# A change to a kernel

A Trainium2 kernel in Tile. Each change is traced through the code before it is run; then its result is given, and at the end why.

## The inputs

From the reference program:

~~~python
D_MODEL = 1024
BATCH = 1
SEQ = 2048
DEPTH = 1
GRID_W = 64
CTX_LEN = 256
N_BRANCH = 4
BRANCH_W = D_MODEL // N_BRANCH
HEAD_DIM = 64
N_HEADS = BRANCH_W // HEAD_DIM
FOURIER_GROUPS = N_HEADS
CHUNK = 64
CONV_K = 5
SSD_STATE = 64
SSD_GROUPS = 2
N_EXPERTS = 16
EXPERT_FF = 1024
EC_CAPACITY_FACTOR = 2
DEEPNORM_ALPHA = (2.0 * DEPTH) ** 0.25
DEEPNORM_BETA = (8.0 * DEPTH) ** -0.25
NORM_EPS = 1e-6
IN_SPLITS = (
    ("a_q", BRANCH_W), ("a_f_fwd", BRANCH_W), ("a_f_bwd", BRANCH_W), ("a_v", BRANCH_W), ("a_g", BRANCH_W),
    ("b_qkv", 3 * BRANCH_W), ("b_g", BRANCH_W), ("b_a", 2 * N_HEADS), ("b_beta", 2 * N_HEADS),
    ("c_u", BRANCH_W),
    ("d_xbc", BRANCH_W + 2 * SSD_GROUPS * SSD_STATE), ("d_z", BRANCH_W), ("d_dt", 2 * N_HEADS),
)
IN_COLS = sum(s for _, s in IN_SPLITS)
kernel_name = "hybrid_bidir_diffusion_trunk"
_first_inputs = setup_inputs
_narrow_inputs = setup_inputs
~~~

The reference program's inputs, by name, type and shape:

~~~text
x: float32 [1, 2048, 1024]
c: float32 [1, 1024]
ctx: float32 [1, 256, 1024]
c_ctx: float32 [1024]
ada_w: float32 [1, 1024, 6144]
ada_b: float32 [1, 6144]
w_in: float32 [1, 1024, 3352]
hgrn_lb_logits: float32 [2, 1, 256]
hgrn_norm_w: float32 [1, 256]
gdn_conv_w: float32 [1, 5, 768]
gdn_a_log: float32 [1, 2, 4]
gdn_dt_bias: float32 [1, 2, 4]
gdn_norm_w: float32 [1, 256]
ssd_conv_w: float32 [1, 5, 512]
ssd_conv_b: float32 [1, 512]
ssd_a_log: float32 [1, 2, 4]
ssd_dt_bias: float32 [1, 2, 4]
ssd_d: float32 [1, 4]
ssd_norm_w: float32 [1, 256]
w_gate: float32 [1, 4, 1024, 1024]
b_gate: float32 [1, 4, 1024]
w_branch: float32 [1, 4, 256, 1024]
w_out: float32 [1, 1024, 1024]
ln1_g: float32 [1, 1024]
ln1_b: float32 [1, 1024]
w_router: float32 [1, 1024, 16]
w_ff_gate: float32 [1, 16, 1024, 1024]
w_ff_up: float32 [1, 16, 1024, 1024]
w_ff_down: float32 [1, 16, 1024, 1024]
ln2_g: float32 [1, 1024]
ln2_b: float32 [1, 1024]
~~~

## The kernel

This version passes the check below. Parts that the changes do not touch are left out, as marked.

~~~python
import math
from contextlib import nullcontext, ExitStack, contextmanager
import numpy as np
import concourse.bass as bass
import concourse.tile as tile
from concourse import mybir
F32 = mybir.dt.float32
F32R = mybir.dt.float32r
BF16 = mybir.dt.bfloat16
I32 = mybir.dt.int32
U16, U32 = mybir.dt.uint16, mybir.dt.uint32
AF = mybir.ActivationFunctionType
OP = mybir.AluOpType
# ... lines 14 to 37 left out
class Kernel:
# ... lines 39 to 121 left out
    def ada_mods(self):
        nc = self.nc
        acc = [self.big() for _ in range(3)]
# ... lines 125 to 146 left out
        for g in (1, 0):
            nc.vector.tensor_tensor(self.mod1[:, g], pv[:, g], self.adb[:, g, :, None].to_broadcast([128, NB, 2]), op=OP.add)
    def rsqrt(self, pool, var, n, scale=1.0, eps=EPS):
        nc = self.nc
        v, rs, t = [pool.tile([128, 72], F32, name="nw" + c, bufs=1)[:, :n] for c in "vrt"]
        if isinstance(eps, float):
            nc.vector.tensor_scalar(v, var, scale, eps, op0=OP.mult, op1=OP.add)
        else:
            nc.vector.scalar_tensor_tensor(v, var, scale, eps, op0=OP.mult, op1=OP.add)
        nc.vector.tensor_scalar(t.bitcast(I32), v.bitcast(I32), 1, None, op0=OP.logical_shift_right)
        nc.vector.tensor_scalar(rs.bitcast(I32), t.bitcast(I32), -1.0, float(0x5f375a00), op0=OP.mult, op1=OP.add)
        for _ in range(3):
# ... lines 159 to 162 left out
    def head_sums(self, sq, blocks, ind):
        nc = self.nc
        nh = ind.shape[1]
        n = sum(m for _, m in blocks[0]) // 128
# ... lines 167 to 176 left out
    def head_rs(self, pool, sq, blocks, scale, ind, eps=EPS):
        ps = self.head_sums(sq, blocks, ind)
        return self.rsqrt(pool, ps, ps.shape[1], scale, eps).rearrange("p (t h) -> p t h", h=ind.shape[1])
# ... lines 180 to 192 left out
    def head_parts(self, pool, rs):
        nc = self.nc
        shape = [128, 2, 8, 2]
        rs = rs.to_broadcast([128, 16, 2]).rearrange("p (g t) h -> p g t h", g=2)
# ... lines 197 to 208 left out
    def head_bc(self, r, t, n):
        ps = self.mx()
        s = slice(t // 8 * 64, t // 8 * 64 + 64)
# ... lines 212 to 232 left out
    def rstd(self, pool, mv, eps=EPS):
# ... lines 234 to 237 left out
        nc.scalar.activation(t, mv[:, 0, 1:], AF.Sqrt, bias=self.eps if eps == EPS else self.eps2)
# ... lines 239 to 252 left out
    def ln1_norm(self, pool, er, xs, eng):
        nc = self.nc
        if er is not None:
# ... lines 256 to 259 left out
        for i, x in enumerate(xs):
            if i % 2:
                nc.gpsimd.tensor_scalar(x, x, rs[:, i:i + 1], nm[:, i:i + 1], op0=OP.mult, op1=OP.add)
            else:
                nc.scalar.activation(x, x, AF.Identity, scale=rs[:, i:i + 1], bias=nm[:, i:i + 1])
    def ln1_out(self, ns, dst, s):
        nc = self.nc
        m = 128 * len(ns)
        for b in range(NB):
# ... lines 269 to 273 left out
            else:
                nc.scalar.activation(ps, ps, AF.Identity, scale=self.mod1[:, 1, b, s:s + 1], bias=self.mod1[:, 0, b, s:s + 1])
# ... lines 276 to 283 left out
    def load_w(self, pieces, src, stride, n, zpool=None, eng=None, q=None, pool=None, early=False):
        nc = self.nc
        if n > 128:
            p = zpool()
            hi, lo = [p.tile([128, NB, n], F32R, name="zp", bufs=2) for _ in range(2)]
# ... lines 289 to 327 left out
    def conv_block(self, pool, w, ctx, wname, wcol, bias, out, row, sums=None, tok=None):
# ... lines 329 to 345 left out
        def post():
            kw = {}
            if bias is not None:
                cb = pool.tile([128, 1], F32, name="cb", bufs=2)
                nc.sync.dma_start(cb, ap(self.a[bias], wcol, [[1, 128], [1, 1]]), allow_slow_non_contiguous=True)
                kw["bias"] = cb
# ... lines 352 to 364 left out
            if sums == "q":
# ... lines 366 to 369 left out
                ps = self.head_sums(sq, [[(o, n) for o, _, n in spans]], self.hind)
                nc.vector.tensor_scalar(self.ssq[:, :, row // 64:row // 64 + 2], ps.rearrange("p (t h) -> p t h", h=2),
                                        64 * EPS, 64 * EPS * EPS, op0=OP.mult, op1=OP.add)
            for o, t, n in spans:
                z = zp[:, o:o + n]
                if tok is not None:
                    self.to_tokens(z, n, tok, t, row, sums)
                if rows is not None:
# ... lines 378 to 388 left out
    def project_plan(self, zpool):
# ... lines 390 to 394 left out
        for h in range(H):
            def fn(ps, t0, n, h=h):
# ... lines 397 to 399 left out
                nc.scalar.activation(f[:, :n], ps[:, :n], AF.Sigmoid, scale=-1.0)
# ... lines 401 to 408 left out
        def conv(nm, b, ctx, wname, wcol, bias, out, row, **kw):
            blocks.append(([(COL[nm] + 128 * b, 128)],
                           lambda w: self.conv_block(zpool(), w, ctx, wname, wcol, bias, out, row, **kw)))
# ... lines 412 to 432 left out
    def project_load(self, i, zpool=None, pool=None):
        pieces = self.blocks[i][0]
        late = i >= self.first
        return self.load_w(pieces, self.a["w_in"], IN_COLS, sum(w for _, w in pieces), zpool,
                           eng=self.nc.gpsimd if late else None, q=self.nc.scalar if late else None, pool=pool)
    def project(self, zpool, close, ws):
# ... lines 439 to 444 left out
        for i in range(3, len(blocks)):
# ... lines 446 to 454 left out
            if post is not None:
# ... lines 456 to 462 left out
    def bounds(self):
# ... lines 464 to 472 left out
        nc.scalar.activation(lg, lg, AF.Exp)
# ... lines 474 to 506 left out
    def stage_z(self, hap):
# ... lines 508 to 515 left out
        def xset(j):
            if j == 0:
                return [lnp.tile([128, D], F32, name="lnx", bufs=4) for _ in range(4)]
# ... lines 519 to 561 left out
        for i, (src, t0, nt, pos, j) in enumerate(plan):
# ... lines 563 to 573 left out
    def bc_row(self, pool, name, off, n, dst=None):
        t = dst if dst is not None else pool.tile([128, n], F32, name="b_" + name)
        self.nc.sync.dma_start(t, ap(self.a[name], off, [[0, 128], [1, n]]))
        return t
    def masks(self, p):
        nc = self.nc
        self.tri = {}
# ... lines 581 to 584 left out
        for k, op in enumerate((OP.is_ge, OP.is_le, OP.is_lt, OP.is_gt)):
# ... lines 586 to 589 left out
            self.tri[128, k], self.tri[64, k] = t, u
    def softplus(self, pool, x, out, shape):
# ... lines 592 to 594 left out
        nc.scalar.activation(e, e, AF.Exp, scale=-1.0)
# ... lines 596 to 612 left out
    def decays(self, pool):
# ... lines 614 to 619 left out
        nc.scalar.activation(par[:, 2:], par[:, 2:], AF.Exp)
        x = pool.tile([128, NT, 16], F32, name="dx_")
        for i, c in ((0, 0), (1, 16)):
            nc.vector.tensor_add(x[:, :, 8 * i:8 * i + 8], tok[:, :, c:c + 8],
                                 par[:, i][:, None, :].to_broadcast([128, NT, 8]))
# ... lines 625 to 629 left out
        nc.vector.tensor_tensor(bv, bv, self.rkk[:, :, None, :].to_broadcast([128, NT, 2, 4]), op=OP.mult)
# ... lines 631 to 633 left out
        for i in range(2):
            nc.vector.scalar_tensor_tensor(la[:, :, 8 * i:8 * i + 8], sp[:, :, 8 * i:8 * i + 8], -1.0,
                                           par[:, 2 + i][:, None, :].to_broadcast([128, NT, 8]),
                                           op0=OP.mult, op1=OP.mult)
        q = pool.tile([128, NT, 32], F32, name="dq")
        for i, c in ((0, 64), (1, 128)):
# ... lines 640 to 642 left out
            for d in range(2):
                src = la[:, :, 8 * i + 4 * d:8 * i + 4 * d + 4]
                nc.tensor.matmul(psg[:, d * n:(d + 1) * n], self.tri[c, d], src, start=True, stop=True)
                nc.tensor.matmul(psr[:, d * n:(d + 1) * n], self.tri[c, 2 + d], src, start=True, stop=True)
            pg = psg[:, :2 * n].rearrange("p (d t h) -> p t d h", d=2, h=4)
            pr = psr[:, :2 * n].rearrange("p (d t h) -> p t d h", d=2, h=4)
            G = q[:, :, 16 * i:16 * i + 8].rearrange("p t (d h) -> p t d h", d=2)
            E = q[:, :, 16 * i + 8:16 * i + 16].rearrange("p t (d h) -> p t d h", d=2)
            for d in range(2):
                nc.vector.tensor_copy(G[:, :, d], pg[:, :, d])
                nc.scalar.activation(E[:, :, d], pg[:, :, d], AF.Exp)
            er = sk[:, 1] if i else self.const([128, NT, 8], F32, "eR")
            for d in range(2):
                nc.scalar.activation(er.rearrange("p t (d h) -> p t d h", d=2)[:, :, d], pr[:, :, d], AF.Exp)
            if i:
                nc.vector.tensor_copy(sk[:, 2], q[:, :, 16:24])
            else:
                gt = self.const([128, NT, 16], F32, "G")
                nc.vector.tensor_copy(gt, q[:, :, :16])
                self.G, self.eG, self.eR = gt[:, :, :8], gt[:, :, 8:], er
# ... lines 663 to 671 left out
        nc.scalar.activation(self.gl64, pst[:, :2 * n].rearrange("p (a t c) -> p a t c", a=2, c=8), AF.Exp)
        nc.scalar.activation(sk[:, 3], pst[:, 2 * n:3 * n].rearrange("p (t c) -> p t c", c=8), AF.Exp)
# ... lines 674 to 701 left out
    def hgrn(self, p):
# ... lines 703 to 708 left out
        fw, bw = slice(0, 64), slice(64, 128)
# ... lines 710 to 716 left out
        for h in range(H):
# ... lines 718 to 726 left out
            for (t0, n) in [(0, CTX)] + [(CTX + 512 * i, 512) for i in range(4)]:
# ... lines 728 to 750 left out
                while s < 64:
# ... lines 752 to 755 left out
                    def fac(r, t):
                        return Pv[r, :, t][:, :, None].to_broadcast([64, nb, s])
                    if lat:
                        for r, t in ((fw, 1), (bw, 0)):
                            nc.scalar.activation(half(qz[s], r, t), half(q, r, t), AF.Copy)
                        nc.vector.copy_predicated(at, self.lev[s][:, None, :].to_broadcast([128, m, 64]),
# ... lines 762 to 776 left out
                c0 = t0 // 64
# ... lines 778 to 781 left out
                for r, sl in ((fw, c0), (bw, c0 - 2 if lat else nl + 2 + c0)):
# ... lines 783 to 791 left out
            r = slice(64 * (h % 2), 64 * (h % 2) + 64)
# ... lines 793 to 804 left out
    def finish(self, p, o, b, norm, gate, out, eps=EPS):
# ... lines 806 to 810 left out
        def sq(_, c, n):
# ... lines 812 to 816 left out
        for g in range(4):
            s = slice(g * 512, g * 512 + 512)
# ... lines 819 to 842 left out
    def to_tokens(self, src, n, name, t0, row, sums=None):
# ... lines 844 to 850 left out
        if sums == "v":
            D4 = [128, m, 2, 64]
            nc.vector.tensor_tensor(u[:, :n].rearrange("p (m h x) -> p m h x", m=m, h=2),
                                    ps[:, :n].rearrange("p (m h x) -> p m h x", m=m, h=2),
                                    heads[:, :, :, None].to_broadcast(D4), op=OP.mult)
# ... lines 856 to 872 left out
    def bc_time(self, t, row, t0, n, r, rep):
        self.nc.sync.dma_start(t[r].rearrange("p (m x) -> p m x", x=128),
                               ap(self.dram("grow", (32, TOT)), row // 2 * 2 * TOT + 2 * t0 + row % 2 * 128,
                                  [[0, rep], [256, n // 128], [1, 128]]))
    NP = TOT // 128
    def gdn_heads(self, p):
        nc, G = self.nc, 6
# ... lines 880 to 885 left out
        B4 = [128, G, 2, 64]
        def tl(name, bufs):
            return p.tile(B4, F32, name=name, bufs=bufs)
        def bc(m):
            return m[:, None, None, :].to_broadcast(B4)
        for b in range(2):
            for g in range(0, self.NP, G):
                mp = slice(g, g + G)
                t0, n = 128 * g, 128 * G
                ml = max(CTX // 128 - g, 0)
                l0 = t0 + 128 * ml - CTX
                nq = G - ml
# ... lines 898 to 901 left out
                kt = p.tile([128, G, 128], F32, name="gkt", bufs=1)
                nc.sync.dma_start(kt, ap(self.dram("gK", (TOT, W)), t0 * W + 128 * b, [[W, 128], [128 * W, G], [1, 128]]))
                def col(t, d):
                    c = 4 * d + 2 * b
                    return t[:, mp, c:c + 2][:, :, :, None].to_broadcast(B4)
                gb = []
                for d in range(2):
                    t = tl("gG", 3)
                    for a in range(2):
                        nc.sync.dma_start(t[64 * a:64 * a + 64].rearrange("p m h i -> p (m h) i"),
                                          ap(grow, (4 * d + 2 * b) * TOT + 2 * t0 + 64 * a, [[0, 64], [128, 2 * G], [1, 64]]))
                    nc.vector.tensor_tensor(t, t, col(self.G, d), op=OP.subtract)
                    gb.append(t)
                E = gb[0]
                nc.vector.tensor_tensor(E, E, gb[1], op=OP.min)
                nc.scalar.activation(E, E, AF.Exp)
# ... lines 918 to 921 left out
                nc.vector.tensor_mul(bs, bs, E)
                A = tl("gA", 4)
                for i in range(2):
                    r = slice(64 * i, 64 * i + 64)
                    ps = self.mx()
                    for j in range(2 * G):
# ... lines 928 to 930 left out
                    nc.vector.tensor_mul(A[:, :, i], ps[:, :64 * G].rearrange("p (m i) -> p m i", i=64), bs[:, :, i])
                for a in range(2):
                    for q in range(2):
                        r = slice(64 * a + 32 * q, 64 * a + 32 * q + 32)
                        nc.sync.dma_start(ap(gA, (144 * b + 8 * g + 2 * a + q) * 1024, [[32, 32], [4096, 2 * G], [1, 32]]),
                                          A[r].rearrange("p m h i -> p (m h) i")[:, :, 32 * q:32 * q + 32])
                nc.gpsimd.tensor_tensor(A, A, bc(self.tm["od"]), op=OP.mult)
                nc.sync.dma_start(ap(gAo, g * W + 128 * b, [[self.NP * W, 128], [W, G], [1, 128]]),
                                  A.rearrange("p m h i -> p m (h i)"))
                Z = tl("gZ", 1)
                for i in range(2):
                    r = slice(64 * i, 64 * i + 64)
                    ps = self.mx()
                    for j in range(2 * ml, 2 * G):
# ... lines 945 to 947 left out
                    nc.vector.tensor_mul(Z[:, ml:, i], ps[:, 64 * ml:64 * G].rearrange("p (m i) -> p m i", i=64), E[:, ml:, i])
                for d, mk in ((0, "ge"), (1, "le")):
# ... lines 950 to 956 left out
                    for i in range(2):
                        r = slice(64 * i, 64 * i + 64)
                        self.bc_time(gq[:, 128 * ml:], 8 + 4 * d + 2 * b + i, CTX + l0, 128 * nq, r, 64)
                    nc.vector.tensor_mul(gq[:, 128 * ml:], gq[:, 128 * ml:], qT[:, 128 * ml:])
                    for i in range(2):
                        r = slice(64 * i, 64 * i + 64)
# ... lines 963 to 966 left out
                    for a in range(2):
                        nc.sync.dma_start(ap(kh, (d * 36 + 2 * g + a) * 16384 + 128 * b, [[256, 64], [32768, G], [1, 128]]),
                                          K[64 * a:64 * a + 64].rearrange("p m h x -> p m (h x)"))
    def gdn_invert(self, p):
# ... lines 971 to 976 left out
        parts = [slice(0, 48), slice(64, 112)]
# ... lines 978 to 987 left out
        for s in range(1, 32):
            t = 32 - s
            for u, rows, cols, row in ((0, slice(0, t), slice(t, 32), t), (1, slice(s, 32), slice(0, s), s - 1)):
                Xv = X[:, u].rearrange("p k (j i) -> p k j i", i=32)
                tmp = p.tile([112, 3, 256], F32, name="iT", bufs=2)[:, :, :t * s].rearrange("p k (r c) -> p k r c", c=s)
                nc.vector.tensor_tensor(tmp, Av[:, :, rows, row:row + 1].to_broadcast([112, 3, t, s]),
                                        Xv[:, :, row:row + 1, cols].to_broadcast([112, 3, t, s]), op=OP.mult)
# ... lines 995 to 1005 left out
    def gdn_merge(self, p):
        nc, NP, G = self.nc, self.NP, 6
# ... lines 1008 to 1010 left out
        B4 = [128, G, 2, 64]
# ... lines 1012 to 1015 left out
        for b in range(2):
            for g in range(0, NP, G):
                def load(t, src, k, a, q):
                    r = slice(64 * a + 32 * q, 64 * a + 32 * q + 32)
                    nc.sync.dma_start(t[r].rearrange("p m h i -> p (m h) i")[:, :, 32 * q:32 * q + 32],
                                      ap(src, (288 * k + 144 * b + 8 * g + 2 * a + q) * 1024, [[32, 32], [4096, 2 * G], [1, 32]]))
# ... lines 1022 to 1028 left out
                nc.sync.dma_start(Ao.rearrange("p m h i -> p m (h i)"),
                                  ap(gAo, g * W + 128 * b, [[NP * W, 128], [W, G], [1, 128]]))
                kt = p.tile(B4, F32, name="gk4", bufs=1)
                nc.sync.dma_start(kt.rearrange("p m h x -> p m (h x)"),
                                  ap(self.dram("gK", (TOT, W)), 128 * g * W + 128 * b, [[W, 128], [128 * W, G], [1, 128]]))
                Q = p.tile(B4, F32, name="gQ4", bufs=1)
                def pairs(i, lhs, rhs):
                    ps = self.mx()
                    for m in range(G):
                        for a in range(2):
                            r = slice(64 * a, 64 * a + 64)
                            nc.tensor.matmul(ps[r, m * 64:m * 64 + 64], lhs[r, m, i], rhs[r, m, i], start=True, stop=True)
                    return ps[:, :64 * G].rearrange("p (m i) -> p m i", i=64)
                for i in range(2):
                    nc.scalar.activation(Q[:, :, i], pairs(i, Ao, blk["D"]), AF.Copy)
                for i in range(2):
                    ps = pairs(i, Q, blk["R"])
                    for a in range(2):
                        r0 = slice(64 * a, 64 * a + 32)
                        r1 = slice(64 * a + 32, 64 * a + 64)
                        nc.scalar.activation(blk["F"][r0, :, i, 32:], ps[r0, :, 32:], AF.Copy, scale=-1.0)
                        nc.scalar.activation(blk["B"][r1, :, i, :32], ps[r1, :, :32], AF.Copy, scale=-1.0)
                Ks = []
                for d in range(2):
                    K = p.tile(B4, F32, name=f"gK4{d}", bufs=1)
                    c = 4 * d + 2 * b
                    nc.gpsimd.tensor_tensor(K, kt, self.eG[:, g:g + G, c:c + 2][:, :, :, None].to_broadcast(B4),
                                            op=OP.mult)
                    Ks.append(K)
                Wt = p.tile([128, G, 2, 2, 64], F32, name="gW4", bufs=1)
                rows = [slice(64, 128), slice(0, 64)]
                for i in range(2):
                    for a in range(2):
                        r = slice(64 * a, 64 * a + 64)
                        ps = self.mx()
                        for m in range(G):
# ... lines 1065 to 1067 left out
                        nc.scalar.activation(Wt[:, :, a, i], ps[:, :64 * G].rearrange("p (m i) -> p m i", i=64), AF.Copy,
                                             scale=-1.0)
                for d, n in ((0, "F"), (1, "B")):
                    ro = (d * 36 + 2 * g) * 32768 + 128 * b
                    for a in range(2):
                        nc.sync.dma_start(ap(gL, ro + a * 32768 + 64 * d * 256, [[256, 64], [65536, G], [1, 128]]),
                                          blk[n][64 * a:64 * a + 64].rearrange("p m h i -> p m (h i)"))
                    nc.sync.dma_start(ap(gL, ro + 64 * (1 - d) * 256, [[256, 64], [32768, 2 * G], [1, 128]]),
                                      Wt[rows[d]].rearrange("p m a h i -> p (m a) (h i)"))
    def gdn_chain(self, p, fp):
# ... lines 1078 to 1081 left out
        U, S = [slice(0, 64), slice(64, 128)], [slice(64, 128), slice(0, 64)]
# ... lines 1083 to 1100 left out
        for s in range(36):
# ... lines 1102 to 1107 left out
            ps = self.mx()
            for h in range(H):
                for d in range(2):
                    nc.tensor.matmul(ps[U[d], h * 64:h * 64 + 64], lw[d][:, h], X[d][:, h], start=True, stop=True)
            for d, c in enumerate(cs):
                nc.vector.tensor_tensor(X[d][U[d]], rows4(ps[U[d], :256]),
                                        bU[U[d], c // 2, c % 2][:, :, None].to_broadcast([64, 4, 64]), op=OP.mult)
            old = list(X)
            if not last:
                kt = p.tile([128, 4, 64], F32, name="gKt", bufs=2)
                for d, c in enumerate(cs):
                    nc.sync.dma_start(kt[U[d]], ap(kh, (d * 36 + c) * 16384, [[256, 64], [64, 4], [1, 64]]))
                    X[d] = newX(d, order[d][s + 1])
                    nc.vector.tensor_tensor(X[d][S[d]], old[d][S[d]],
                                            self.gl64[S[d], c % 2, c // 2, 4 * d:4 * d + 4][:, :, None].to_broadcast([64, 4, 64]),
                                            op=OP.mult)
                ps = self.mx()
                for h in range(H):
                    for d in range(2):
                        nc.tensor.matmul(ps[S[d], h * 64:h * 64 + 64], kt[U[d], h], old[d][U[d], h], start=True, stop=True)
                for d in range(2):
                    nc.vector.tensor_tensor(X[d][S[d]], X[d][S[d]], rows4(ps[S[d], :256]), op=OP.add)
            for d, c in enumerate(cs):
                if c >= ncx:
                    n = c - ncx
                    at = p.tile([128, 4, 64], F32, name=f"gAt{d}", bufs=2)
                    nc.sync.dma_start(at, ap(rec, (d * nl + n) * 32768, [[256, 128], [64, 4], [1, 64]]))
                    ps = self.mx()
                    for h in range(H):
                        nc.tensor.matmul(ps[64 * (h % 2):64 * (h % 2) + 64, h // 2 * 64:h // 2 * 64 + 64], old[d][:, h],
                                         at[:, h], start=True, stop=True)
                    o = oG[:, :, n * 64:n * 64 + 64]
                    pv = ps[:, :128].rearrange("p (b i) -> p b i", i=64)
                    if n in seen:
                        nc.vector.tensor_tensor(o, o, pv, op=OP.add)
                    else:
                        nc.scalar.activation(o, pv, AF.Copy)
                    seen.add(n)
        for b in range(2):
            eps = p.tile([128, SEQ // 128, 2], F32, name="geps", bufs=2)
            nc.vector.tensor_copy(eps, self.ssq[:, :, 2 * b:2 * b + 2])
            self.finish(fp, oG[:, b], b, "gdn_norm_w", "bg", "oB", eps.rearrange("p t h -> p (t h)"))
    def early(self):
        tc = self.tc
        with tc.tile_pool(name="dc", bufs=1, reuse_waits="tile") as p:
            self.masks(p)
            self.tri_masks(p)
            self.decays(p)
        with tc.tile_pool(name="g1", bufs=1, reuse_waits="tile") as p:
            self.gdn_heads(p)
        with tc.tile_pool(name="g2", bufs=1, reuse_waits="tile") as p:
            self.gdn_invert(p)
    def ssd_early(self, p):
        nc, NT = self.nc, self.NT
        dxB = self.dram("dxB", (384, TOT))
        xT, BT = [p.tile([128, TOT], F32, name="s" + n) for n in ("xT0", "BT")]
        for t, r in ((xT, 0), (BT, 256)):
            nc.sync.dma_start(t, ap(dxB, r * TOT, [[TOT, 128], [1, TOT]]))
        xt, bt = [p.tile([128, NT, 128], F32, name="s" + n) for n in ("xt0", "bt")]
        self.transposed(xT, xt, NT)
        self.transposed(BT, bt, NT)
        self.sx = xT, BT, xt, bt
    def ssd(self, p):
        nc, NT = self.nc, self.NT
        ncx = CTX // 128
        dxB, dC = self.dram("dxB", (384, TOT)), self.dram("dC", (128, SEQ))
        dsk = p.tile([128, 2], F32, name="sD")
        for h in range(H):
            nc.sync.dma_start(dsk[64 * (h % 2):64 * (h % 2) + 64, h // 2:h // 2 + 1], ap(self.a["ssd_d"], h, [[0, 64], [1, 1]]))
        nw = p.tile([128, 2], F32, name="snw")
        nc.sync.dma_start(nw, ap(self.a["ssd_norm_w"], 0, [[1, 128], [128, 2]]), allow_slow_non_contiguous=True)
        sk = p.tile([128, 4, NT, 8], F32, name="ssk")
        nc.sync.dma_start(sk.rearrange("p k t c -> p (k t c)"), self.dram("sk", (128, 32 * NT)))
        dt, G, gl = sk[:, 0], sk[:, 2], sk[:, 3]
        xT0, BT, xt0, bt = self.sx
        ed = p.tile([128, NT, 8], F32, name="sed")
        tri = []
        for op in (OP.is_ge, OP.is_le):
            t = p.tile([128, 128], F32, name="stri", bufs=2)
            nc.vector.tensor_scalar(t, self.it, 0.0, None, op0=op)
# ... lines 1188 to 1193 stand in the diff
        CCs, Ss, xs = [], [], [xt0]
        def load(b):
            if b:
                xT = p.tile([128, TOT], F32, name="sxT1")
                nc.sync.dma_start(xT, ap(dxB, b * 128 * TOT, [[TOT, 128], [1, TOT]]))
                xs.append(p.tile([128, NT, 128], F32, name="sxt1"))
                self.transposed(xT, xs[1], NT)
            else:
                xT = xT0
            ys.append(xT)
            Ss.append(p.tile([128, NT + 1, 2, 64], F32, name="sS", bufs=2))
        def steps(b, i):
            h = 2 * b + i
            S = Ss[b]
            for g in range(0, NT, 4):
                m = min(4, NT - g)
                Bh = p.tile([128, 4, 2, 64], F32, name="sBh", bufs=3)
                for d in range(2):
                    nc.vector.tensor_tensor(Bh[:, :m, d], bt[:, g:g + m, b],
                                            ed[:, g:g + m, 4 * d + h:4 * d + h + 1].to_broadcast([128, m, 64]), op=OP.mult)
                ps = self.mx()
                for j in range(m):
                    nc.tensor.matmul(ps[:, j * 64:j * 64 + 64], Bh[:, j].rearrange("p d n -> p (d n)"),
                                     xs[b][:, g + j, i * 64:i * 64 + 64], start=True, stop=True)
                pv = ps[:, :64 * m].rearrange("p (c x) -> p c x", x=64)
                nc.scalar.activation(S[fw, g + 1:g + 1 + m, i], pv[fw], AF.Copy)
                k = ncx if g == 0 else 0
                if k:
                    nc.scalar.activation(S[bw, NT - 1:NT - 1 + k, i], pv[bw, :k], AF.Copy)
                nc.scalar.activation(S[bw, g + k - 1:g + m - 1, i], pv[bw, k:], AF.Copy)
            for c in range(1, NT - 1):
                t = NT - c
                for r, dst, src, ch, d in ((fw, c + 1, c, c, 0), (bw, t, t + 1, t - NT + 1 if t >= NT - 1 else t + 1, 1)):
                    k = 4 * d + h
                    nc.vector.scalar_tensor_tensor(S[r, dst, i], S[r, src, i], gl[r, ch, k:k + 1], S[r, dst, i],
                                                   op0=OP.mult, op1=OP.add)
        def outs(b, g):
            if g == 0:
                CCs.append(p.tile([128, SEQ], F32, name="sCC"))
                for d in range(2):
                    nc.sync.dma_start(CCs[b][64 * d:64 * d + 64], ap(dC, 64 * b * SEQ, [[SEQ, 64], [1, SEQ]]))
            S, CC, xT, xt = Ss[b], CCs[b], ys[b], xs[b]
            kr = slice(64 * b, 64 * b + 64)
            t0 = CTX + g * 512
            c0 = t0 // 128
            pc = self.mx()
            for j in range(4):
                s = slice(t0 + j * 128, t0 + j * 128 + 128)
                nc.tensor.matmul(pc[:, j * 128:j * 128 + 128], BT[kr, s], CC[kr, s.start - CTX:s.stop - CTX],
                                 start=True, stop=True)
# ... lines 1244 to 1267 stand in the diff
                for d in range(2):
                    self.bc_time(Ce, 24 + 4 * d + h, t0, 512, slice(64 * d, 64 * d + 64), 64)
                nc.vector.tensor_mul(Ce, Ce, CC[:, t0 - CTX:t0 - CTX + 512])
                for j in range(4):
                    out = po[64 * i:64 * i + 64, j * 128:j * 128 + 128]
                    nc.tensor.matmul(out, xt[:, c0 + j, i * 64:i * 64 + 64], E[:, j], start=True, stop=False)
                    nc.tensor.matmul(out, S[:, c0 + j, i], Ce[:, j * 128:j * 128 + 128], start=False, stop=True)
            y = xT[:, t0:t0 + 512]
            nc.vector.scalar_tensor_tensor(y, y, dsk[:, b:b + 1], po, op0=OP.mult, op1=OP.add)
            z = p.tile([128, 512], F32, name="sG", bufs=4)
            nc.sync.dma_start(z, ap(self.dram("dz", (W, SEQ)), b * 128 * SEQ + g * 512, [[SEQ, 128], [1, 512]]))
            nc.vector.tensor_mul(y, y, z)
            def sq(*_):
                nc.scalar.activation(z, y, AF.Square)
                return z
            ps = self.head_sums(sq, [[(0, 512)]], self.ones[:, :1])
            nc.vector.tensor_copy(ss[:, b, 4 * g:4 * g + 4, 0], ps)
        load(0)
        for i in range(2):
            steps(0, i)
        for g in range(4):
            outs(0, g)
            (load, lambda b: steps(b, 0), lambda b: steps(b, 1), lambda b: None)[g](1)
        for g in range(4):
            outs(1, g)
        nc.vector.tensor_add(ss[:, 0], ss[:, 0], ss[:, 1])
        self.head_sel(p, name="sBh", bufs=3)
        rs = self.rsqrt(p, ss[:, 0, :, 0], SEQ // 128, 1.0 / W)
        rs = self.head_parts(p, rs[:, :, None])
        for g in range(4):
            s = slice(CTX + g * 512, CTX + g * 512 + 512)
            r = self.head_bc(rs, 4 * g, 512)
            for b in range(2):
                nc.vector.scalar_tensor_tensor(ys[b][:, s], ys[b][:, s], nw[:, b:b + 1], r, op0=OP.mult, op1=OP.mult)
                nc.sync.dma_start(ap(self.dram("oD", (W, SEQ)), b * 128 * SEQ + g * 512, [[SEQ, 128], [1, 512]]), ys[b][:, s])
    def fourier(self, p):
        nc = self.nc
        fc = p.tile([128, 256], F32, name="ufc")
        nc.sync.dma_start(fc, self.a["dft_c"])
        fch, fcl = [p.tile([128, 256], F32R, name="ufc" + s) for s in "hl"]
        self.split(fc, fch, fcl)
        n2, n4 = SEQ // 2, SEQ // 4
        for b in range(2):
            u = p.tile([128, SEQ], F32, name="uu", bufs=1)
            nc.sync.dma_start(u, ap(self.dram("uT", (W, SEQ)), b * 128 * SEQ, [[SEQ, 128], [1, SEQ]]))
            v = p.tile([128, SEQ], F32, name="uv", bufs=1)
            nc.vector.tensor_sub(v[:, n2:], u[:, :n2], u[:, n2:])
            nc.vector.tensor_add(u[:, :n2], u[:, :n2], u[:, n2:])
            nc.vector.tensor_sub(v[:, n4:n2], u[:, :n4], u[:, n4:n2])
            nc.vector.tensor_add(v[:, :n4], u[:, :n4], u[:, n4:n2])
            vh = p.tile([128, SEQ], F32R, name="uvh", bufs=1)
            vl = p.tile([128, SEQ], F32R, name="uvl", bufs=1)
            self.split(v, vh, vl)
            o = p.tile([128, SEQ], F32, name="uo", bufs=1)
            for n, nk, nq, off in (("o", 8, 512, n2), ("e", 4, 258, 0), ("f", 4, 256, n4)):
                yh, yl = [p.tile([128, 8, 256], F32R, name="uy" + s, bufs=1) for s in "hl"]
                for k in range(nk):
                    s = slice(off + k * 128, off + k * 128 + 128)
                    ps = self.mx()
                    self.mm3(ps[:, :256], [(vh[:, s], vl[:, s])], [(fch, fcl)])
                    nc.scalar.activation(yh[:, k], ps[:, :256], AF.Copy)
                    nc.vector.tensor_sub(yl[:, k], ps[:, :256], yh[:, k])
                pp = [self.mx(), self.mx()]
                for k in range(nk):
                    raw = p.tile([128, 2, 512], F32, name="uraw", bufs=2)
                    h, l = [p.tile([128, 2, 512], F32R, name="um" + s, bufs=2) for s in "hl"]
                    for i, t in enumerate("cs"):
                        nc.sync.dma_start(raw[:, i, :nq], ap(self.a[f"dft_{n}{t}"], 128 * nq * k, [[nq, 128], [1, nq]]))
                    self.split(raw[:, :, :nq], h[:, :, :nq], l[:, :, :nq])
                    for i in range(2):
                        self.mm3(pp[i][:, :nq], [(yh[:, k, i * 128:i * 128 + 128], yl[:, k, i * 128:i * 128 + 128])],
                                 [(h[:, i, :nq], l[:, i, :nq])], first=k == 0, last=k == nk - 1)
                sn = p.tile([128, 512], F32, name="usn", bufs=2)
                nc.scalar.activation(sn[:, :nq], pp[1][:, :nq], AF.Copy)
                cs = pp[0]
                if n == "e":
                    nc.vector.tensor_sub(o[:, 0:1025:4], cs[:, :257], sn[:, :257])
                    nc.vector.tensor_add(self.rev(o, 4 * 511, -4, 255), cs[:, 1:256], sn[:, 1:256])
                elif n == "f":
                    nc.vector.tensor_sub(o[:, 2:1024:4], cs[:, :256], sn[:, :256])
# ... lines 1348 to 1370 left out
    def gates(self):
# ... lines 1372 to 1380 left out
        def done(i, ps, s):
            t = self.wp.tile([128, 512], F32, name="ev", bufs=3)
            nc.scalar.activation(t, ps, AF.Tanh, scale=0.5, bias=self.bgate[:, i:i + 1])
# ... lines 1384 to 1389 left out
        def turn(i, ws, j, tile):
            s, hi, lo = tile
            ps = [self.big() for _ in ws]
# ... lines 1393 to 1424 left out
    def branch(self, p, i, n, acc):
# ... lines 1426 to 1431 left out
        for b in range(NB):
# ... lines 1433 to 1438 left out
            s = slice(b % 2 * 128, b % 2 * 128 + 128)
# ... lines 1440 to 1452 left out
    def combine(self, p, rc):
# ... lines 1454 to 1459 left out
        for i in (2, 3, 0, 1):
            t = p.tile([128, NB, 512], F32, name="t", bufs=2)
            for n in range(4):
                self.branch(p, i, n, t)
                if old is not None:
# ... lines 1465 to 1490 left out
    def router_weights(self, p):
# ... lines 1492 to 1499 left out
        nc.vector.tensor_tensor(z, self.wrt, c[:, 0, :, None].to_broadcast(shape), op=OP.mult)
        nc.vector.tensor_tensor(self.wrt, self.wrt, c[:, 1, :, None].to_broadcast(shape), op=OP.mult)
# ... lines 1502 to 1509 left out
    def out_proj(self, p, i, t, eng=None):
# ... lines 1511 to 1515 left out
        s = slice(i % 4 * 128, i % 4 * 128 + 128)
# ... lines 1517 to 1525 left out
        for j in range(2):
            ps = self.big()
            c = slice(j * 512, j * 512 + 512)
# ... lines 1529 to 1542 left out
        if eng is None:
            nc.vector.scalar_tensor_tensor(h, x, mv[:, 0, :1], sc2, op0=OP.subtract, op1=OP.mult)
            nc.vector.scalar_tensor_tensor(h, h, rs, sh2, op0=OP.mult, op1=OP.add)
        else:
            nc.scalar.activation(h, x, AF.Identity, scale=rs, bias=nm)
# ... lines 1548 to 1563 left out
    def route_consts(self, p, tmp):
# ... lines 1565 to 1571 left out
        for n, t in (("before", OP.is_gt), ("ones", None)):
            c[n] = p.tile([128, 128], BF16, name="r" + n)
            if t is None:
# ... lines 1575 to 1598 left out
        for j in range(2):
            nc.vector.tensor_tensor(c["pre"][:, j], tf[:, j, :, None].to_broadcast(shape[:1] + shape[2:]),
                                    ef[:, None, :].to_broadcast(shape[:1] + shape[2:]), op=OP.mult)
# ... lines 1602 to 1612 left out
    def route(self, p):
# ... lines 1614 to 1625 left out
        nc.vector.tensor_sub(lg, lg, m[:, :, None].to_broadcast(TE))
        nc.scalar.activation(lg, lg, AF.Exp)
        nc.vector.tensor_reduce(m, lg, axis=mybir.AxisListType.X, op=OP.add)
        nc.vector.reciprocal(m, m)
        nc.vector.tensor_mul(lg, lg, m[:, :, None].to_broadcast(TE))
# ... lines 1631 to 1683 left out
            nc.tensor.matmul(pv[:, :T], c["before"], s, start=False, stop=True)
# ... lines 1685 to 1689 left out
        lb = left[:, None, :].to_broadcast(TE)
# ... lines 1691 to 1716 left out
    def first_rows(self, p, rk, s):
# ... lines 1718 to 1726 left out
        nc.vector.tensor_tensor(B[:, :, 1], c["parts"], kk[:, :, None].to_broadcast([128, T, 2]), op=OP.mult)
# ... lines 1728 to 1742 left out
    def places(self, p, g):
# ... lines 1744 to 1748 left out
        A, B, Bf = [p.tile([128, D], F32, name="fx", bufs=4)[:].rearrange("p (t e a) -> p t e a", t=T, e=4) for _ in range(3)]
        A, B = A.bitcast(F32R), B.bitcast(F32R)
        nc.vector.tensor_tensor(A, hi[:, :, g:g + 4, None].to_broadcast(bc), c["io1"][:, None, None, :].to_broadcast(bc),
                                op=OP.is_equal)
        nc.vector.tensor_tensor(Bf, low[:, :, g:g + 4, None].to_broadcast(bc), c["io"][:, None, None, :].to_broadcast(bc),
                                op=OP.is_equal)
        nc.gpsimd.tensor_tensor(B, Bf, c["tok"][:, :, None, None].to_broadcast(bc), op=OP.mult)
        def rest():
# ... lines 1757 to 1761 left out
            nc.vector.tensor_tensor(u, ps.rearrange("p (e b) -> p e b", b=16),
                                    c["bm"][:, :, None].to_broadcast([64, 4, 16]), op=OP.mult)
# ... lines 1764 to 1769 left out
    def experts(self, p, q):
# ... lines 1771 to 1776 left out
        hid, ws, py, silu = {}, {}, {}, []
# ... lines 1778 to 1786 left out
        def up(e, f):
# ... lines 1788 to 1796 left out
            s = slice(f % 2 * 128, f % 2 * 128 + 128)
# ... lines 1798 to 1812 left out
        def down(e, f):
# ... lines 1814 to 1823 left out
            if f == 0:
                py[e] = [self.big() for _ in range(4)]
# ... lines 1826 to 1830 left out
        def add(e, f, w, h, js):
            for j in js:
                c, t = slice(j % 2 * 512, j % 2 * 512 + 512), slice(j // 2 * 128, j // 2 * 128 + 128)
                self.mm3(py[e][j], [(h[0][:, t], h[1][:, t])], [(w[0][:, c], w[1][:, c])], first=f == 0, last=f == NF - 1)
        def weighted(e, k):
            y = q.tile([128, D], F32, name="ey", bufs=2)
            for j in range(2):
                c = slice(j * 512, j * 512 + 512)
# ... lines 1839 to 1862 left out
        for e in (l - 2, l - 1, l):
            load, norm, _ = self.chosen(q, lambda e=e: ix[e - 1])
            job(e, 2, load, norm, lambda: None)
        load, _, xs = self.chosen(q, lambda: ix[l])
        job(l, 6, load)
        for e in range(EXPERTS):
            for f in range(NF):
                up(e, f)
                if old is not None:
# ... lines 1872 to 1896 left out
    def final_norm(self, p, xs):
# ... lines 1898 to 1903 left out
        nc.scalar.activation(y, y, AF.Identity, scale=rs[:, 1:], bias=nm[:, 1:])
# ... lines 1905 to 1990 left out
~~~

## The check

Each version is built for the chip and then run in the instruction-level simulator with its race detector on. The run must end, and the outputs must be finite and agree with the reference within bounds. A version can fail by a data race, a semaphore race, a deadlock, NaN or inf, wrong values, a read of memory that it has not written, or a refusal by the build. The simulator fills memory that was never written with NaN and refuses most reads of bytes that still belong to an earlier tile. Tile gives a tile its slot at its first write; tiles of one tag take their slots in the order in which the code first writes them, while other ready work may be reordered; a deadlock over slots is found when the kernel is built. The race detector takes semaphore waits and drains, with what follows from them, as order. Queue order serves between TensorE's matmuls and transposes, except in the row-tile case below; on another engine it does not order a compute instruction's write after an earlier compute instruction's read, whatever the distance. It also counts as data races, when nothing orders them, two engines on one PSUM bank and 32-partition quadrant, reads included; two matmuls from different row tiles of one tiling mode into one bank and quadrant; and two Pool instructions in which different Q7 cores both read or both write the same 16 partitions, the cores being counted from each operand's start partition. A wait on an engine's compute instruction covers its earlier compute instructions. Most reads of SBUF or PSUM bytes last written under another tensor's name are refused, padding included.

## Change 1, to the kernel above

~~~diff
--- before.py
+++ after.py
@@ -1188,6 +1188,8 @@
             tri.append(t)
         bt = bt.rearrange("p t (b n) -> p t b n", b=2)
         nc.vector.tensor_mul(ed, sk[:, 1], dt)
+        nG = G
+        nc.vector.tensor_scalar(nG, G, -1.0, None, op0=OP.mult)
         ss = p.tile([128, 2, SEQ // 128, 1], F32, name="sss")
         ys = []
         fw, bw = slice(0, 64), slice(64, 128)
@@ -1244,24 +1246,17 @@
             po = self.mx()
             for i in range(2):
                 h = 2 * b + i
-                E = None
+                gb = [p.tile([128, 4, 128], F32, name="sG", bufs=4) for _ in range(2)]
+                ds = [p.tile([128, 4, 128], F32, name="sds", bufs=2), p.tile([128, 4, 128], F32, name="sd2", bufs=1)]
                 for d in range(2):
-                    gb = p.tile([128, 4, 128], F32, name="sG", bufs=4)
-                    self.bc_time(gb.rearrange("p c i -> p (c i)"), 16 + 4 * d + h, t0, 512, slice(0, 128), 128)
-                    nc.vector.tensor_sub(gb, gb, G[:, c0:c0 + 4, 4 * d + h:4 * d + h + 1]
-                                         .to_broadcast([128, 4, 128]))
-                    if E is None:
-                        E = gb
-                    else:
-                        nc.vector.tensor_tensor(E, E, gb, op=OP.min)
-                nc.scalar.activation(E, E, AF.Exp)
-                ds = p.tile([128, 4, 128], F32, name="sds", bufs=2)
-                d2 = p.tile([128, 4, 128], F32, name="sd2", bufs=1)
-                for d, t in ((0, ds), (1, d2)):
-                    nc.gpsimd.tensor_tensor(t, tri[d][:, None, :].to_broadcast([128, 4, 128]),
-                                            dt[:, c0:c0 + 4, 4 * d + h:4 * d + h + 1].to_broadcast([128, 4, 128]),
-                                            op=OP.mult)
-                nc.gpsimd.tensor_tensor(ds, ds, d2, op=OP.add)
+                    k = slice(4 * d + h, 4 * d + h + 1)
+                    self.bc_time(gb[d].rearrange("p c i -> p (c i)"), 16 + 4 * d + h, t0, 512, slice(0, 128), 128)
+                    for j in range(4):
+                        nc.scalar.activation(gb[d][:, j], gb[d][:, j], AF.Exp, bias=nG[:, c0 + j, k])
+                        nc.scalar.activation(ds[d][:, j], tri[d], AF.Identity, scale=dt[:, c0 + j, k])
+                E, (ds, dsb) = gb[0], ds
+                nc.vector.tensor_tensor(E, E, gb[1], op=OP.min)
+                nc.vector.tensor_tensor(ds, ds, dsb, op=OP.add)
                 nc.vector.tensor_mul(E, E, pc.rearrange("p (c i) -> p c i", i=128))
                 nc.vector.tensor_mul(E, E, ds)
                 Ce = p.tile([128, 512], F32, name="sBh", bufs=3)
~~~

### Trace

1. The hunks, in order.
 - Hunk 1: `nG = G` gives `sk[:, 2]` a second name, and a VectorE `tensor_scalar` negates it in place (NT*8 fp32 per partition).
 - Hunk 2, tiles: two `sG` tiles (bufs=4), one `sds` (bufs=2) and one `sd2` (bufs=1) are declared at the top of each `i` trip.
 - Hunk 2, per `d`: one `bc_time` DMA, then four ScalarE Exp instructions with bias `nG[:, c0 + j, k]` and four ScalarE Identity instructions with scale `dt[:, c0 + j, k]`.
 - Hunk 2, after the `d` loop: VectorE `min` of the two exponentials and VectorE `add` of the two masks. The VectorE subtract, the joint Exp and three GpSimd instructions are gone.

2. In-place negation: does anything else need the positive G? The binding is `dt, G, gl = sk[:, 0], sk[:, 2], sk[:, 3]`. `ed` reads `sk[:, 1]` and `dt`, and `steps` reads `gl`, which is slice 3. The only use of `G` in the printed part of `ssd` was the removed `tensor_sub`. The negation runs once, before `load(0)`, so it cannot flip the sign twice. The bytes come from the DMA into `sk` and are read under the same tile, so the access history gives DMA, then VectorE, then ScalarE. Input and output of the negation coincide exactly. The Trainium skill warns about a partially overlapping input and output when VectorE splits an access over two ports; with identical patterns each element is read before its own write. The values are correct.

3. Shapes. For b=1, i=1, d=1: h=3, k=slice(7, 8). For g=0: t0=256, c0=2, so j=0..3 picks columns 2 to 5. For g=2 the columns are 10 to 13, and for g=3 t0=1792 and c0=14, so 14 to 17. NT = 2304/128 = 18, so column 17 is the last one. `nG[:, c0 + j, k]` is [128, 1], `gb[d][:, j]` is [128, 128] and `tri[d]` is [128, 128]. Everything starts at partition 0. All of it is fp32 in SBUF and a legal [128,1] pointer scalar: the Trainium skill page "ScalarE: Activation LUTs" gives `func(scale * in + bias)` with immediate or per-partition operands. The Identity call passes no bias, and other activations here pass a pointer scale with a bias or an immediate scale with none. Bias and scale are independent operands of that formula, so an omitted bias is zero and the result is `tri*dt`.

4. Names. `E, (ds, dsb) = gb[0], ds` evaluates its right side first, so `E` is gb[0], `ds` is the sds tile and `dsb` is the sd2 tile. `k` and `j` are local to `outs`; `kr` is separate and already computed. The later `for d` and `for j` loops rebind their own variables.

5. First writes. For i=0 they are gb[0] (DMA), sds, gb[1] (DMA), sd2. All four j blocks of each tile are written: 4*128=512 columns, which is the full tile. The DMA fills all 512 columns and all 128 partitions before the Exps. No byte of NaN fill is read.

6. Slots. `sG` takes gb0, gb1 (i=0), then gb0, gb1 (i=1), then `z`. With four slots, `z` waits until one of these four tiles is released: gb1 of i=0 is last read by the VectorE min, gb0 of i=0 by the `xt` matmuls of i=0. Those matmuls need `pc`, VectorE work on E, and `Ce`, and none of them needs `z`. The order and number of `sG` first writes match the code before the change. `sd2` has one slot: at i=1 its ScalarE write waits for the VectorE add of i=0. Can that form a cycle? The add needs sds and sd2 of i=0, which ScalarE wrote earlier. No instruction between the two needs a later ScalarE result. `sds` has two slots, released at `tensor_mul(E, E, ds)`, so the third use (next g) waits on the first, long finished. There is no deadlock and the space is unchanged.

7. Races. The min reads ScalarE's outputs, so a semaphore covers it. Each ScalarE in-place Exp reads and writes the same range. The four j blocks are disjoint. The next DMA into an `sG` slot waits for its release, which depends on all accessors. No PSUM operand was added: `pc` is still read only by VectorE in this loop, and the GpSimd instructions are gone. Removed waits went only with removed instructions.

8. Mathematics. Before: exp(min(a0, a1)) with a_d = g_d(i) - G_d(j). After: min(exp(a0), exp(a1)). Exp is monotone, so the two agree up to the table's error. The Trainium skill gives exp a measured error of at most 165 ULP, about 2e-5 relative, and the same table served before. The mask sum ge*dt0 + le*dt1 is unchanged, including the diagonal, which gets both terms.

9. Overflow. Can one of the exponentials be inf? `la` is -softplus times exp of a parameter, so the forward sum falls with time and the backward sum rises. Off the diagonal, one of a0, a1 is positive and the other negative. The positive one can reach the decay total of a 128-token block. If that exceeds about 88.7, Exp gives inf in `gb`. The min then takes the partner, which is at most 1, so E stays finite and correct. Every off-diagonal cell has one nonpositive argument and the diagonal has two zeros. The inf is consumed by the first VectorE instruction after it and never meets a multiplication by 0. No NaN arises and the output stays finite.

10. Does an intermediate inf count? The stated requirement is finite outputs, yet NaN or inf on the way may also be caught. The size depends on the decay parameter and the dt bias, whose values are left out. A mean of dt times A above 0.69 per token would reach overflow. That is plausible for a strong head and absent with small dt. The printed lines do not decide it.

11. Activation tables. Exp and Identity alternate. Identity is a cheap filler function that the Trainium skill says appears in every set, so the Exp set stays usable. The loads are placed in any case.

12. Weighing. Indices, slots, ordering and operand legality all close. The one open matter is the transient positive exponential before `min`, which the `OP.min` line removes from the data path before anything multiplies it. The riskiest new access is the ScalarE read of the negated G as a bias, closed by the single in-place write before `load(0)` under the same tile. The forecast is a pass, with inf on the way as the main alternative.

Verdict before the run: it passes the check (chance of passing: 64 in 100).

### Result

The version produced NaN or inf.

~~~text
NonfiniteError: dt.float32@sG_12962_set:[[512, 128], [1, 128]]_acted has 8128 nonfinite elements, 49.609375%
~~~

## Trying a fix

Steps 9 and 10 found this fault. `sG` is `gb[d]`; 8128 = 128*127/2 is one strict triangle of a j block, 49.609375% of 16384. Every positive argument overflowed at `AF.Exp`. The repair must put `OP.min` before Exp, keeping the per-block bias on ScalarE.

~~~diff
--- before.py
+++ after.py
@@ -1253,8 +1253,9 @@
                     self.bc_time(gb[d].rearrange("p c i -> p (c i)"), 16 + 4 * d + h, t0, 512, slice(0, 128), 128)
                     for j in range(4):
-                        nc.scalar.activation(gb[d][:, j], gb[d][:, j], AF.Exp, bias=nG[:, c0 + j, k])
+                        nc.scalar.activation(gb[d][:, j], gb[d][:, j], AF.Identity, bias=nG[:, c0 + j, k])
                         nc.scalar.activation(ds[d][:, j], tri[d], AF.Identity, scale=dt[:, c0 + j, k])
                 E, (ds, dsb) = gb[0], ds
                 nc.vector.tensor_tensor(E, E, gb[1], op=OP.min)
+                nc.scalar.activation(E, E, AF.Exp)
                 nc.vector.tensor_tensor(ds, ds, dsb, op=OP.add)
                 nc.vector.tensor_mul(E, E, pc.rearrange("p (c i) -> p c i", i=128))
~~~

Identity leaves finite differences in both `sG` tiles, and the minimum is at most zero up to rounding, so the single Exp of `E` cannot overflow. No tile or byte is added. The new ScalarE wait on the VectorE `min` depends only on earlier Identity writes, so it closes no cycle with the one `sd2` slot. The remaining risk is a second fault behind the first, in the `nG` bias or the scaled masks, and it looks small. Chance of passing: 90 in 100.

The patched version passed the check.

The run confirms that `OP.min` ahead of a single Exp removes the nonfinite tile; the patched version was not run on a chip. The patch cures the fault: no out-of-range exponential is formed. It gives up the separate per-block Exps, so the joint one waits for the VectorE minimum, while subtraction and masks stay on ScalarE. "Every positive argument overflowed" can be said only of the block that the message reports.

## Why change 1 failed

The check rejects a nonfinite intermediate, as the message shows by refusing the activation's own tile. Before the change, `min` bounded the exponent ahead of Exp.

On a chip (not run), `min` would discard a +inf in favour of a partner of at most 1, before any multiplication, so the code points to a checker-only objection.

The trace in hindsight. Steps 10 and 12 went wrong. Step 9 had derived the mechanism. Step 10 then asked "Does an intermediate inf count?", left it open, and step 12 ranked a pass first because `OP.min` clears the value afterwards. That assumed that only what reaches the output matters, though the check lists NaN or inf as a failure in itself, beside its demand for finite outputs.

Step 10 also treated overflow as a matter of a strong head, with a mean above 0.69 per token. That threshold (88.7/128; the farthest pair is 127 steps apart, which gives about 0.70) concerns the farthest pair only. A whole strict triangle, as the count suggests, means more than 88.7 in every single step of that block.

The magnitudes are not printed, but the removed lines were: `op=OP.min` stood before `nc.scalar.activation(E, E, AF.Exp)`, and `gdn_heads` keeps the same order. Step 8 used monotonicity to equate the two orders; that holds for the final value but says nothing about the range of the intermediate. The closures on slots, shapes and ordering agree with the printed code, and the patched version, which leaves those parts alone, passed.

To carry over. When a change moves Exp ahead of a `min` that bounded its argument, check the range of each exponential separately, masked triangle included, because this check rejects a nonfinite intermediate even if the next instruction discards it.
